# A change to a kernel

A Trainium2 kernel in Tile. Each change is traced through the code before it is run; then its result is given, and at the end why.

## The inputs

From the reference program:

~~~python
D_MODEL = 1024
BATCH = 1
SEQ = 4096
DEPTH = 1
D_MIX = D_MODEL
D_ATTN = D_MIX // 2
D_POOL = D_MIX - D_ATTN
HEAD_DIM = 64
N_Q_HEADS = D_ATTN // HEAD_DIM
N_KV_HEADS = 2
Q_PER_KV = N_Q_HEADS // N_KV_HEADS
D_KV = N_KV_HEADS * HEAD_DIM
WINDOW = 128
BLOCK = 128
N_BUCKETS = 32
MAX_DISTANCE = 128
POOL_WINDOWS = (2, 4, 8, 16)
N_POOL_GROUPS = len(POOL_WINDOWS)
POOL_GROUP = D_POOL // N_POOL_GROUPS
D_IN = 2 * D_ATTN + 2 * D_KV + 2 * D_POOL
EPS = 1e-6
NEG = -1e30
kernel_name = "hymba_bidir_swa_pool_hybrid"
_drawn_inputs = setup_inputs
def setup_inputs(seed: int = 0) -> dict:
    key = jax.random.key(seed)
    ks = jax.random.split(key, 10)
    f32 = jnp.float32
    x = jax.random.normal(ks[0], (BATCH, SEQ, D_MODEL), f32)
    pre_norm_g = 1.0 + 0.05 * jax.random.normal(ks[1], (DEPTH, D_MODEL), f32)
    w_in = jax.random.normal(ks[2], (DEPTH, D_MODEL, D_IN), f32) * D_MODEL ** -0.5
    rel_bias = 0.5 * jax.random.normal(ks[3], (N_BUCKETS, N_Q_HEADS), f32)
    attn_sink = 0.5 * jax.random.normal(ks[4], (DEPTH, N_Q_HEADS), f32)
    pool_w = jax.random.normal(ks[5], (DEPTH, N_POOL_GROUPS, POOL_GROUP, POOL_GROUP), f32) * POOL_GROUP ** -0.5
    pool_scale = 1.0 + 0.1 * jax.random.normal(ks[6], (DEPTH, D_POOL), f32)
    w_out = jax.random.normal(ks[7], (DEPTH, D_MIX, D_MODEL), f32) * D_MIX ** -0.5
    post_norm_g = 1.0 + 0.05 * jax.random.normal(ks[8], (DEPTH, D_MODEL), f32)
    return {"x": x, "pre_norm_g": pre_norm_g, "w_in": w_in, "rel_bias": rel_bias,
            "attn_sink": attn_sink, "pool_w": pool_w, "pool_scale": pool_scale,
            "w_out": w_out, "post_norm_g": post_norm_g}
def setup_inputs(seed=0):
    import zlib
    import numpy as np
    out = dict(_drawn_inputs(seed))
    spreads = {}
    factors = {'attn_sink': 8.0}
    for name, (base, spread) in spreads.items():
        noise = np.random.default_rng([zlib.crc32(name.encode()), seed]).standard_normal(out[name].shape)
        drawn = base * np.exp(spread * noise) if base else spread * noise
        out[name] = __import__('jax').numpy.asarray(drawn.astype(out[name].dtype))
    for name, factor in factors.items():
        out[name] = (out[name] * factor).astype(out[name].dtype)
    return out
~~~

## The kernel

This version passes the check below. Parts that the changes do not touch are left out, as marked.

~~~python
from contextlib import ExitStack
import numpy as np
import concourse.bass as bass
import concourse.tile as tile
from concourse import mybir
from concourse._compat import with_exitstack
F32 = mybir.dt.float32
F16 = mybir.dt.float16
BF16 = mybir.dt.bfloat16
I32 = mybir.dt.int32
AF = mybir.ActivationFunctionType
ALU = mybir.AluOpType
PSUM = bass.MemoryType.PSUM
DRAM = bass.MemoryType.DRAM
P = 128
# ... lines 16 to 18 left out
T = 512
NM = S // T
# ... lines 21 to 44 left out
class Steps:
# ... lines 46 to 67 left out
    def run(self):
# ... lines 69 to 77 left out
        free = dict.fromkeys(("PE", "DVE", "ACT", "POOL", "SP", "NET"), 0.0)
# ... lines 79 to 109 left out
        self.begun, self.end = begun, max(free.values())
        for n in sorted(range(n_steps), key=lambda n: (begun[n], n)):
            _, _, _, fn, args, _, _ = self.steps[n]
            fn(*args)
@with_exitstack
def hybrid_layer(ctx: ExitStack, tc, io, out):
    nc = tc.nc
    ctx.enter_context(nc.allow_low_precision("float16 pairs that carry a float32"))
    const = ctx.enter_context(tc.tile_pool(name="const", bufs=1))
    comm = ctx.enter_context(tc.tile_pool(name="comm", bufs=2))
    dram = ctx.enter_context(tc.tile_pool(name="dram", bufs=1, space=DRAM))
    gemm = ctx.enter_context(tc.tile_pool(name="gemm", bufs=1, space=PSUM))
    XB0 = const.tile([P, 8192], F16, name="xb0")
    XT0 = const.tile([P, 8192], F16, name="xt0")
    XB1 = const.tile([P, 8192], F16, name="xb1")
    NT = const.tile([P, 3 * D], F32, name="nt")
    g_pre = const.tile([P, KT], F32, name="g_pre")
    ones16 = const.tile([P, P], BF16, name="ones16")
    mhalf = const.tile([P, 1], F32, name="mhalf")
    wb_h = XB0[:, : 6 * D].rearrange("p (a k c) -> p a k c", a=6, k=KT)
    wb_l = XT0[:, : 6 * D].rearrange("p (a k c) -> p a k c", a=6, k=KT)
    bias = NT.rearrange("p (h k) -> p h k", h=NH)
    sw = const.tile([P, 18], F32, name="sw")
    sc = const.tile([P, 18], F32, name="sc")
    isc = const.tile([P, 18], F32, name="isc")
    cg = const.tile([P, 8], F32, name="cg")
    uf = const.tile([P, 1], F32, name="uf")
    gaf = const.tile([P, 1], F32, name="gaf")
    gs = const.tile([P, 1], F32, name="gs")
    gh = const.tile([P, 1], F32, name="gh")
    gsc = const.tile([P, KT], F32, name="gsc")
    cg0 = const.tile([P, 4], F32, name="cg0")
    com = const.tile([P, 1], F32, name="com")
    rat = const.tile([P, 2], F32, name="rat")
    invc = const.tile([P, NH], F32, name="invc")
    negc = const.tile([P, NH], F32, name="negc")
    nsink = const.tile([P, NH], F32, name="nsink")
    rowsc = const.tile([P, KT], F32, name="rowsc")
    sigma = const.tile([P, 1], F32, name="sigma")
    epss = const.tile([P, 1], F32, name="epss")
    psc = const.tile([P, 4], F32, name="psc")
    rs_scr = dram.tile([NM, T], F32, name="rs_scr")
    f_row = dram.tile([NH, 512], F32, name="f_row")
    f_scr = dram.tile([NH, FR + 1, NF], F32, name="f_scr")
    x_scr = dram.tile([NU, P, 2, 2, HK, UT], F16, name="x_scr")
    yp_scr = dram.tile([NB, P, 4, P], F32, name="yp_scr")
    ga_scr = dram.tile([NB, P, 4, P], F32, name="ga_scr")
    wb_scr = dram.tile([6, P, 2, D], F16, name="wb_scr")
    w_scr = dram.tile([8, P, 2, HK, 512], F16, name="w_scr")
    def scale_pow(dst, n2, floor, top):
        m2 = comm.tile([P, 1], F32, name="m2", tag="m2")
        nc.vector.tensor_reduce(out=m2, in_=n2, axis=mybir.AxisListType.XY, op=ALU.max)
        scale_of(dst, m2, floor, top)
    def scale_of(dst, m2, floor, top):
        m3 = comm.tile([P, 1], F32, name="m3", tag="m3")
        nc.vector.tensor_scalar(
            out=m3, in0=m2, scalar1=floor, scalar2=2.0 / (top * top), op0=ALU.max, op1=ALU.mult
        )
        m4 = comm.tile([P, 1], F32, name="m4", tag="m4")
        nc.vector.tensor_scalar(
            out=m4.bitcast(I32), in0=m3.bitcast(I32), scalar1=24, scalar2=127,
            op0=ALU.logical_shift_right, op1=ALU.bitwise_xor,
        )
        nc.vector.tensor_scalar(
            out=m4.bitcast(I32), in0=m4.bitcast(I32), scalar1=23, scalar2=None,
            op0=ALU.logical_shift_left,
        )
        src = m4 if dst.shape[-1] == 1 else m4.to_broadcast(list(dst.shape))
        nc.vector.tensor_scalar(out=dst, in0=src, scalar1=2.0**63, scalar2=None, op0=ALU.mult)
    with ExitStack() as actx:
        pa = actx.enter_context(tc.tile_pool(name="pa", bufs=1))
        psa = actx.enter_context(tc.tile_pool(name="psa", bufs=1, space=PSUM))
        GP, UU, GA = range(3)
        XT1 = pa.tile([P, 8192], F16, name="xt1")
        RAW = pa.tile([P, 4, D], F32, name="raw")
        wq = pa.tile([P, 21, 2, 2, HK, P], F16, name="wq")
        ubuf = pa.tile([P, 4, T + 24], F32, name="ubuf")
        sg = pa.tile([P, 4, T + 8], F32, name="sg")
        ident = pa.tile([P, P], F32, name="ident")
        onesf = pa.tile([P, P], F32, name="onesf")
# ... lines 190 to 195 stand in the diff
        yt = [pa.tile([P, T + 24], F32, name=f"yt{i}") for i in range(2)]
        ws = pa.tile([P, T + 24], F32, name="ws")
        pw = ws[:, :T].rearrange("p (j c) -> p j c", j=4)
        turns = dict.fromkeys(("sq", "n2", "wup"), 0)
        def turn(name):
            turns[name] += 1
            return turns[name] % 2
        def operand(tile):
            return tile.rearrange("p (u b v k t) -> p u b v k t", u=2, b=2, v=2, k=HK)
        def flat32(tile):
            return tile.bitcast(F32)
        xb = [operand(XB0), operand(XB1)]
        xt = [t.rearrange("p (o v k t) -> p o v k t", o=4, v=2, k=HK) for t in (XT0, XT1)]
        A11, A12, A21, A22, S1, S2, S3, S4 = range(8)
        slot = {}
        for q, places in ((GP, (4, 5, 6, 7, 6, 3, 20, 2)), (UU, (12, 13, 14, 15, 14, 11, 0, 10)),
                          (GA, (16, 17, 18, 19, 18, 8, 1, 9))):
            for op, i in enumerate(places):
                slot[q, op] = i
        wq32 = wq.bitcast(F32).rearrange("p n v s k c -> p n (v s k c)").rearrange(
            "p n (s c) -> p n s c", s=2
        )
        raws = {GP: wq32[:, 0:4], UU: wq32[:, 8:12],
                GA: RAW.rearrange("p n (s c) -> p n s c", s=2)}
        def raw_keys(q, i):
            if q == GA:
                return [f"RAW{i}"]
            i += 8 * (q == UU)
            return [f"w{i}h", f"w{i}l"]
        def tile_keys(q, si):
            a = si // 2
            return [f"tile{q}.{si}"] + raw_keys(q, 2 * a) + raw_keys(q, 2 * a + 1)
        def quarter_keys(q, i):
            return [f"tile{q}.{2 * (i // 2)}", f"tile{q}.{2 * (i // 2) + 1}"] + raw_keys(q, i)
        T1, T3, T2, T4 = range(4)
        M0, SL = 19.0, 2.65
        M1 = M0 + SL * 24 + 12.0
        EV = 25.0
        def start(m):
            return M1 + SL * 21 * (m - 1)
        st = Steps()
        do = st.add
        def dve(n):
            return 0.1 + n * 0.0012
        def act(n):
            return 0.2 + n * 0.00088
        def pool(n):
            return 0.15 + n * 0.0023
        def ld(key, dst, src, mb, r=(), w=()):
            do("SP", 0.45, key, nc.sync.dma_start, dst, src, r=r, w=w, dma=mb / 0.3)
        def t_scalar(eng, out, in0, s1, op0, s2=None, op1=None):
            if op1 is None:
                eng.tensor_scalar(out=out, in0=in0, scalar1=s1, scalar2=None, op0=op0)
            else:
                eng.tensor_scalar(out=out, in0=in0, scalar1=s1, scalar2=s2, op0=op0, op1=op1)
        V, G, A = nc.vector, nc.gpsimd, nc.scalar
        def tt(eng, out, in0, in1, op):
            eng.tensor_tensor(out=out, in0=in0, in1=in1, op=op)
        def stt(out, in0, scalar, in1, op0, op1):
            V.scalar_tensor_tensor(out=out, in0=in0, scalar=scalar, in1=in1, op0=op0, op1=op1)
        def first_use():
            A.activation(pa.tile([P, 1], F32, name="dummya"), mhalf, AF.Silu)
        def square(m, i, src):
            A.activation(src, src, AF.Square, scale=X_SQ, accum_out=ssq[m % 2][:, i : i + 1])
        def root(m, cs):
            s = ssq[m % 2][:, cs]
            t_scalar(G, s, s, EPS, ALU.add)
            tt(G, rs4[:, cs], s, mhalf.to_broadcast(list(s.shape)), ALU.pow)
        do("DVE", 0.3, -9, lambda: V.memset(mhalf, -0.5), w=["mhalf"])
        do("DVE", 0.3, -9, lambda: V.memset(ones16, 1.0), w=["ones"])
        do("POOL", 0.3, -9, lambda: G.memset(onesf, 1.0), w=["onesf"])
        do("ACT", 1.6, -9, first_use, r=["mhalf"])
        x_blk = [io["x"][b * P : (b + 1) * P, :] for b in range(NB)]
        xT = io["xT"].rearrange("(b k p) (m t) -> k p b m t", b=2, p=P, t=T)
        def w_src(si):
            return io["w_a"][si]
        def w_load(q, i, key):
            dst = raws[q][:, 2 * (i // 2) : 2 * (i // 2) + 2, i % 2]
            src = w_src((A_GP if q == GP else A_GA) + i).rearrange("p (k g) c -> p k (g c)", k=2)
            ld(key, dst, src, 0.5, w=[f"tile{q}.{i}"])
        row_t = {}
        def row_load():
            row_t["b"] = pa.tile([32, NH], F32, name="rbias")
            nc.sync.dma_start(row_t["b"], io["rel_bias"])
            row_t["o"] = yt[0][:32, :T]
            nc.sync.dma_start(row_t["o"], io["onehot"])
        def row_prod():
            row_t["p"] = psa.tile([NH, 512], F32, name="fp", tag="n20")
            nc.tensor.matmul(row_t["p"], row_t["b"], row_t["o"], start=True, stop=True)
        def row_keep():
            row_t["s"] = row_t["o"][:NH]
            A.copy(row_t["s"], row_t["p"])
        def row_store():
            nc.sync.dma_start(f_row, row_t["s"])
        do("SP", 0.9, -4.5, row_load, w=["row", "yt0"], dma=0.3)
        n0 = flat32(XB1).rearrange("p (k u b t) -> p k u b t", k=HK, u=2, b=2)
        bc = {}
        def tok(u):
            return slice(u * UT, u * UT + UT)
        for u in range(2):
            for c in range(HK):
                ld(-9 + 5.5 * u + 0.1 * c, n0[:, c, u], io["x0"][u, c], 0.25, w=[f"n0.{c}.{u}"])
            if u == 0:
                ld(-8.65, g_pre, io["g_pre"], 0.02, w=["gpre"])
                ld(-8.64, ident, io["ident"], 0.06, w=["ident"])
            for i in range(2):
                w_load(GP, 2 * u + i, -8 + 4 * u)
        def spread_tile(n, tag):
            return psa.tile([P, n], F32, name=f"sp{n}", tag=f"wup{tag}")
        def gain_most():
            g2 = comm.tile([P, KT], F32, name="g2", tag="g2")
            m2 = comm.tile([P, 1], F32, name="m2", tag="m2")
            tt(V, g2, g_pre, g_pre, ALU.mult)
            V.tensor_reduce(out=m2, in_=g2, axis=mybir.AxisListType.X, op=ALU.max)
            bc["m"] = m2
        def gain_spread():
            bc["g"] = spread_tile(P, 0)
            nc.tensor.matmul(bc["g"], bc["m"].to_broadcast([P, P]), ident, start=True, stop=True)
        def gain_scale():
            m2 = comm.tile([P, 1], F32, name="m2", tag="m2")
            V.tensor_reduce(out=m2, in_=bc.pop("g"), axis=mybir.AxisListType.X, op=ALU.max)
            scale_of(gs, m2, 1e-30, H_SCALE)
            t_scalar(V, gsc, g_pre, gs, ALU.mult)
            t_scalar(V, gh, gs, 1.0 / H_SCALE, ALU.mult)
        do("DVE", 0.5, -6, gain_most, r=["gpre"], w=["gmost"])
        def turn_over(n):
            t = psa.tile([P, 2, 2 * P], F32, name=f"idle{n}", tag="v")
            for _ in range(n):
                nc.tensor.matmul(t[:, 0, :P], ones16, ones16, start=True, stop=True,
                                 skip_group_check=True)
        do("PE", 5.5, -9, turn_over, 52, r=["ones"], w=["bankv", "turned"])
        do("PE", 0.3, -6, gain_spread, r=["ident", "gmost", "turned"], w=["bc", "spread0"])
        do("PE", 2.3, -6, turn_over, 40, r=["ones", "spread0"], w=["bankv"])
        do("DVE", 1.4, -6, gain_scale, r=["gpre"], w=["gs", "bc"])
        xsq = NT[:, : 2 * D].rearrange("p (k b t) -> p k b t", k=HK, b=2)
        def first_square(c):
            A.activation(xsq[:, c], n0[:, c, 0], AF.Square, scale=X_SQ)
        def first_add(c, d):
            tt(V, xsq[:, d], xsq[:, d], xsq[:, c], ALU.add)
        def first_fold():
            tt(V, xsq[:, 3, 0], xsq[:, 3, 0], xsq[:, 3, 1], ALU.add)
        def first_sum():
            bc["s"] = spread_tile(2, 1)
            for i in range(2):
                nc.tensor.matmul(
                    bc["s"][:, i : i + 1], xsq[:, 3, 0, i * P : (i + 1) * P], onesf[:, 0:1],
                    start=(i == 0), stop=True, skip_group_check=True,
                )
        def first_eps():
            t_scalar(V, ssq[0][:, 0:2], bc.pop("s"), EPS, ALU.add)
        def first_root(cs):
            tt(G, rs4[:, cs], ssq[0][:, cs], mhalf.to_broadcast([P, 2]), ALU.pow)
        def bc_new():
            bc[0] = psa.tile([P, T], F32, name="bc0", tag="wup0")
        def spread(m, i):
            nc.tensor.matmul(
                bc[m][:, i * P : (i + 1) * P], rs4[:, i : i + 1].to_broadcast([P, P]), ident,
                start=True, stop=True, skip_group_check=True,
            )
        def spread_all(m):
# ... lines 356 to 363 stand in the diff
                rows, rs_scr[m].rearrange("(o t) -> o t", o=1).to_broadcast([P, T])
            )
        def n_view(m, c):
            return NT[:, (c % 2) * D : (c % 2 + 1) * D].rearrange("p (b t) -> p b t", b=2)
        def norm(m, c, b):
            n = n_view(m, c)[:, b]
            k = HK * b + c
            stt(n, n, gsc[:, k : k + 1], bc[m], ALU.mult, ALU.mult)
        def norm_half(c, u):
            for b in range(2):
                n, k = n0[:, c, u, b], HK * b + c
                stt(n, n, gsc[:, k : k + 1], bc[0][:, tok(u)], ALU.mult, ALU.mult)
        def b_out(m, c, v, u=None):
            x = xb[m % 2][:, :, :, v, c, :]
            return x.rearrange("p u b t -> p b u t") if u is None else x[:, u]
        def b_in(m, c, u=None):
            if u is not None:
                return n0[:, c, u]
            return n_view(m, c).rearrange("p b (u t) -> p b u t", u=2)
        LOW0 = ((), ())
        def b_high(m, c, u=None):
            A.copy(b_out(m, c, 0, u), b_in(m, c, u))
        def b_low(m, c, u=None):
            tt(G if u is not None and c in LOW0[u] else V, b_out(m, c, 1, u), b_in(m, c, u), b_out(m, c, 0, u), ALU.subtract)
        ts = NT[:, 2 * D : 3 * D].rearrange("p (o t) -> p o t", o=4)
        def t_sums(m, c, eng):
            n = b_in(m, c)
            tt(eng, ts[:, 0:2], n[:, :, 1], n[:, 0], ALU.subtract)
            tt(eng, ts[:, 2], n[:, 1, 1], ts[:, 0], ALU.subtract)
            tt(eng, ts[:, 3], n[:, 1, 0], ts[:, 2], ALU.subtract)
        def t_out(m, c, v):
            return xt[m % 2][:, :, v, c, :]
        def t_high(m, c):
            A.copy(t_out(m, c, 0), ts)
        def t_low(m, c):
            tt(V, t_out(m, c, 1), ts, t_out(m, c, 0), ALU.subtract)
        do("POOL", 0.01, -4, bc_new, w=["bc"])
        for c in range(HK):
            do("ACT", act(512), -5 + 0.1 * c, first_square, c,
               r=[f"n0.{c}.0"], w=[f"xsq{c}"])
        for c, d in ((0, 1), (2, 3), (1, 3)):
            do("DVE", dve(512), -4, first_add, c, d, r=[f"xsq{c}"], w=[f"xsq{d}"])
        do("DVE", dve(256), -4, first_fold, w=["xsq3"])
        do("PE", 0.5, -4, first_sum, r=["onesf", "xsq3"], w=["wup1", "summed"])
        do("DVE", 0.2, -4, first_eps, w=["wup1", "ssq0"])
        do("POOL", 0.8, -3, first_root, slice(0, 2), r=["mhalf", "ssq0"], w=["rs0"])
        for i, t, k in ((2, xn1, "xn"), (3, NT[:, 2 * D : 3 * D], "ts")):
            ld(-2.5 + 0.1 * i, t, x_blk[i], 0.5, w=[k])
            do("ACT", 1.3, 14 + 0.1 * i, square, 0, i, t, w=[k, f"ssq0.{i}"])
        do("POOL", 1.0, -3, root, 0, slice(2, 4), r=["mhalf", "ssq0.2", "ssq0.3"], w=["rs1"])
        for u in range(2):
            for i in (2 * u, 2 * u + 1):
                do("PE", 0.3, -3, spread, 0, i, r=["ident", f"rs{u}", "bc"], w=[f"bc{i}"])
            k = (9.4, 19.5)[u]
            for c in range(HK):
                do("DVE", 0.85, k + 0.5 * c, norm_half, c, u,
                   r=["gs"] + [f"bc{i}" for i in (2 * u, 2 * u + 1)],
                   w=[f"n0.{c}.{u}"])
                do("ACT", act(512), k + 0.5 * c + 0.1, b_high, 0, c, u, r=[f"n0.{c}.{u}"],
                   w=[f"xb0.{c}.{u}h"])
                e, us = ("POOL", 1.4) if c in LOW0[u] else ("DVE", dve(512))
                do(e, us, k + 0.5 * c + 0.2, b_low, 0, c, u,
                   r=[f"n0.{c}.{u}", f"xb0.{c}.{u}h"], w=[f"xb0.{c}.{u}l"])
        for i in range(4):
            w_load(GA, i, 10 + 0.1 * i)
        n0s = [f"n0.{c}.{h}" for c in range(HK) for h in range(2)]
        def x_operands(m, c, key, eng):
            b = m % 2
            n = f"n{0 if m == 0 else 1}.{c if m == 0 else c % 2}"
            more = n0s if m == 1 else []
            if m:
                do("ACT", act(D), key, b_high, m, c, r=[n], w=[f"xb{b}.{c}h"] + more)
                do("DVE", dve(D), key + 0.5, b_low, m, c, r=[n, f"xb{b}.{c}h"], w=[f"xb{b}.{c}l"])
            e = G if eng == "POOL" else V
            us = pool(512) + 2 * pool(256) if eng == "POOL" else dve(512) + 2 * dve(256)
            do(eng, us, key, t_sums, m, c, e, r=[n], w=["ts"])
            do("ACT", act(D), key + 0.2, t_high, m, c, r=["ts"], w=[f"xt{b}.{c}h"])
            do("DVE", dve(D), key + 0.5, t_low, m, c, r=["ts", f"xt{b}.{c}h"], w=[f"xt{b}.{c}l"])
        n2_t = {}
        def w_square(raw, z):
# ... lines 444 to 489 left out
        def sum_weights(q, scale, group, key, step, eng, again=False):
# ... lines 491 to 514 left out
        for i, op, key in ((0, A11, 9.5), (1, A12, 12.5)):
# ... lines 516 to 530 left out
        for i, op, key in ((2, A21, 16.0), (3, A22, 17.0)):
# ... lines 532 to 574 left out
        cc = [pa.tile([P, 2, 2 * P], F32, name=f"cc{i}") for i in range(5)]
# ... lines 576 to 582 left out
        def plain(q, base):
            ops = {(0, 0): A11, (0, 1): A12, (1, 0): A21, (1, 1): A22}
            for n, (a, h) in enumerate(((0, 0), (1, 0), (0, 1), (1, 1))):
# ... lines 586 to 604 left out
                else:
# ... lines 606 to 609 left out
                    do("SP", 0.9, t + 1.0, ga_out, 0, a, h, cc[i], r=[f"cc{i}"], dma=0.9)
# ... lines 611 to 613 left out
        def quad(m, q, g):
# ... lines 615 to 646 left out
            def after(slot, c, ck, a, h):
# ... lines 648 to 651 left out
                else:
                    do("ACT", act(512) + 0.1, base + SL * slot + 1.0 - EV,
                       lambda: silu(c, c, a, GA), r=extra[q], w=[ck])
                    do("SP", 0.9, base + SL * slot + 2.0, ga_out, m, a, h, c, r=[ck], dma=0.9)
# ... lines 656 to 676 left out
            else:
# ... lines 678 to 680 left out
                do("SP", 0.9, base + SL * 9 + 1.0, ga_out, m, 1, 0, c, r=[ck], dma=0.9)
# ... lines 682 to 699 left out
            if m == NM - 1:
                e = cur[:, o + T : o + T + 8]
                tt(V, e, e, edge[:, j, 8:16], ALU.mult)
            stt(t[:, :K], cur[:, o : o + K], 1.0 / w, u[:, 8 : 8 + K], ALU.mult, ALU.subtract)
        def span_k(m):
            return (8 if m == 0 else 0), T + 8 * (m == NM - 1)
        def pool_gate(m, j):
            a, b = span_k(m)
            t = yt[j % 2][:, a:b]
            tt(G, t, t, sg[:, j, a:b], ALU.mult)
        def pool_store(m, j):
            t, b = yt[j % 2], m * BPM
            if m:
                nc.sync.dma_start(yp_scr[b - 1, :, j, P - 8 :], t[:, 0:8])
            nc.sync.dma_start(
                yp_scr[b : b + 3, :, j, :].rearrange("b p t -> p b t"),
                t[:, 8 : 8 + 3 * P].rearrange("p (b t) -> p b t", b=3),
            )
            n = P if m == NM - 1 else P - 8
            nc.sync.dma_start(yp_scr[b + 3, :, j, :n], t[:, 8 + 3 * P : 8 + 3 * P + n])
        def pooling(m, key):
            for j in range(4):
                a = j // 2
                yk = f"yt{j % 2}"
                do("DVE", (j + 2) * 0.73, key + 2.5 * j, pool_tile, m, j,
                   r=[f"u{a}0", f"u{a}1", "edge", "uh"], w=[yk, "ws"])
                do("POOL", pool(T), key + 2.5 * j + 2, pool_gate, m, j,
                   r=[f"sg{a}0", f"sg{a}1", "sh"], w=[yk])
                do("SP", 1.6, key + 2.5 * j + 4, pool_store, m, j, r=[yk], dma=0.9)
            if m < NM - 1:
                do("DVE", 0.2, key + 11, lambda: V.tensor_copy(ubuf[:, :, :16], ubuf[:, :, T : T + 16]),
                   r=[f"u{a}{h}" for a in range(2) for h in range(2)], w=["uh"])
                do("DVE", 0.2, key + 13, lambda: V.tensor_copy(sg[:, :, :8], sg[:, :, T : T + 8]),
                   r=[f"sg{a}{h}" for a in range(2) for h in range(2)], w=["sh"])
        for u in range(2):
            do("SP", 0.45, 60 + u, lambda u=u: nc.sync.dma_start(x_scr[u], xb[0][:, u]),
               r=[f"xb0.{c}.{h}{v}" for c in range(HK) for h in range(2) for v in "hl"], dma=3.5)
        norms(range(24, 28), 28, [tile_view(GA, i) for i in range(4)],
              [tile_keys(GA, i) for i in range(4)], "a4", slice(4, 8))
        def ga_flags():
            w_gates(cg[:, 4:8], slice(4, 8))
            t_scalar(V, gaf, sc[:, 4:5], GA_EVAC * H_SCALE, ALU.mult)
        do("DVE", 0.4, 46, ga_flags, r=["swa4"], w=["swga4"])
        plain_weights(GA, (sw[:, 4:5],) * 2, ("a4",) * 2, (32, 34, 40, 42))
        ld(9, pw, io["pool_w"].rearrange("j p c -> p j c"), 0.25, w=["ws"])
        wut = flat32(XT0).rearrange("p (j c) -> p j c", j=4)
        def u_prod(j, half):
            pp = n2_t["up", j, half] = psa.tile(
                [P, 4, P], F32, name=f"wup{j}_{half}", tag=f"wup{half}"
            )
            for k in range(4):
                kk = half * 4 + k
                nc.tensor.matmul(
                    pp[:, k], wut[:, j, kk * P : (kk + 1) * P], pw[:, j], start=True, stop=True
                )
        def u_square(j, half, z):
            A.activation(
                sqt[z][:, half * 512 : half * 512 + 512].rearrange("p (k c) -> p k c", k=4),
                n2_t["up", j, half], AF.Square,
            )
        def u_keep(j, half):
            dst = raws[UU][:, 2 * (j // 2) + half, j % 2].rearrange("p (k c) -> p k c", k=4)
            A.copy(dst, n2_t["up", j, half])
        bcs = [f"bc{i}" for i in range(4)]
        U0 = 36.0
        b = turn("n2")
        for j in range(4):
            ld(9.5 + 0.1 * j, wut[:, j], io["w_uT"][j], 0.5, w=[f"wut{j}"])
            z = turn("sq")
            for half in range(2):
                t = U0 + 4 * j + 2 * half
                do("PE", 1.0, t, u_prod, j, half, r=["ws", f"wut{j}"], w=[f"wup{half}"] + bcs)
                do("ACT", act(512), t + 1.2, u_square, j, half, z, r=[f"wup{half}"], w=[f"sqt{z}"])
                do("ACT", act(512), t + 1.2, u_keep, j, half, r=[f"wup{half}"],
                   w=[f"tile{UU}.{j}{half}"])
            do("PE", 0.5, U0 + 4 * j + 5, w_norm, z, "u4", j, 4, b, r=["ones", f"sqt{z}"],
               w=[f"n2{b}"])
        for j in range(4):
            do("DVE", 0.01, U0, lambda: None, r=[f"tile{UU}.{j}{half}" for half in range(2)],
               w=[f"tile{UU}.{j}"])
        do("DVE", 1.5, U0 + 18, w_scale, "u4", slice(8, 12), r=["gs"], w=[f"n2{b}", "swu4", "u4"])
        plain_weights(UU, (sw[:, 8:9],) * 2, ("u4",) * 2, (52, 54, 60, 62))
        def pads():
            V.memset(ubuf[:, :, 0:16], 0.0)
            V.memset(ubuf[:, :, T + 16 : T + 24], 0.0)
        do("DVE", 0.3, 30, pads, w=["uh", "u00", "u01", "u10", "u11"])
        ld(40, edge.rearrange("p a b -> p (a b)"),
           io["edge"].rearrange("(o a) -> o a", o=1).to_broadcast([P, 64]), 0.05, w=["edge"])
        plain(GA, M0 + SL * 8 + 2)
        plain(UU, M0 + SL * 16 + 8)
        sum_weights(GP, com, "gc", M1 - 16, 3.0, "DVE", True)
        sum_weights(UU, sw[:, 8:9], "u4", M1 + 8, 3.0, "DVE")
        sum_weights(GA, sw[:, 4:5], "a4", M1 + 27, 3.0, "DVE")
# ... lines 793 to 799 stand in the diff
                t = key - 9 - early + 3 * i if m > 1 else 20 + i
                ld(t - 3, xn, x_blk[BPM * m + i], 0.5, w=[k])
                do("ACT", 1.3, t, square, m, i, xn, w=[k, f"ssq{m % 2}.{i}"])
            do("POOL", 1.0, key + 3 - early, root, m, slice(0, 4), r=[f"ssq{m % 2}.{i}" for i in range(4)] + ["mhalf"],
               w=["rs4", "rs0", "rs1"])
            if m < MS:
                spread_key = f"wup{m % 2}"
# ... lines 807 to 816 stand in the diff
                ld(k - 9, n_view(m, c), xT[c][:, :, m], 0.5,
                   w=[n] + ([f"xsq{i}" for i in range(HK)] if m == 1 and c < 2 else []))
                for h in range(2):
                    do("DVE", dve(512), k + h, norm, m, c, h, r=["gs", spread_key], w=[n])
                x_operands(m, c, k + 2, "DVE")
            if m < NM - 1:
                for u in range(2):
                    do("SP", 0.45, key + 55 + 4 * u,
                       lambda u=u: nc.sync.dma_start(x_scr[2 * m + u], xb[b][:, u]),
                       r=xkeys(m, "b"), dma=3.5)
        total = pa.tile([P, KT], F32, name="total")
        def total_square(z, src, j, scale=1.0):
            A.activation(sqt[z], src, AF.Square, scale=scale, accum_out=total[:, j : j + 1])
        def total_norm(name, cols, b):
            n2_t[name] = psa.tile([P, cols.stop - cols.start], F32, name=f"tn{name}", tag=f"n2{b}")
            nc.tensor.matmul(n2_t[name], onesf, total[:, cols], start=True, stop=True)
        def total_scale(name, cols):
            scale_of(sw[:, cols], n2_t.pop(name), 1e-20, W_SCALE)
            t_scalar(V, sc[:, cols], sw[:, cols], gh, ALU.mult)
            V.reciprocal(isc[:, cols], sc[:, cols])
        def wb_steps(j, key):
            s = 2 * (j % 2)
            raw, stage = RAW[:, s], RAW[:, s + 1].bitcast(F16).rearrange("p (v c) -> p v c", v=2)
            rk, sk = f"RAW{s}", f"RAW{s + 1}"
            si = SB + j
            ld(key - 6, raw, io["w_b"][j].rearrange("p k c -> p (k c)"), 0.5, w=[rk])
            if j == B_V:
                norms([key], key + 2, [raw], [[rk]], f"b{j}", slice(si, si + 1))
            else:
                z, b = turn("sq"), turn("n2")
                do("ACT", act(D) + 0.2, key, total_square, z, raw, j, r=[rk], w=[f"sqt{z}", f"tot{j}"])
                do("PE", 0.1, key + 0.5, total_norm, j, slice(j, j + 1), b, r=["onesf", f"tot{j}"],
                   w=[f"n2{b}"])
                do("DVE", 1.3, key + 2, total_scale, j, slice(si, si + 1), r=["gs"],
                   w=[f"n2{b}", f"swb{j}"])
            do("ACT", act(D), key + 4,
               lambda: A.activation(stage[:, 0], raw, AF.Copy, scale=sw[:, si : si + 1]),
               r=[rk, f"swb{j}"], w=[sk])
            do("DVE", dve(D), key + 6,
               lambda: stt(stage[:, 1], raw, sw[:, si : si + 1], stage[:, 0], ALU.mult,
                           ALU.subtract),
               r=[rk, f"swb{j}"], w=[sk])
            do("SP", 0.45, key + 8, lambda: nc.sync.dma_start(wb_scr[j], stage), r=[sk],
               w=[f"wbs{j}"], dma=1.8)
        def bias_rows():
            nc.sync.dma_start(
                f_scr,
                f_row.rearrange("h (o f) -> h o f", o=1).to_broadcast([NH, FR + 1, NF]),
            )
        def row_steps(key):
            do("SP", 0.45, key, row_store, r=["yt0"], w=["frow"], dma=0.1)
            do("SP", 0.45, key + 10, bias_rows, r=["frow"], w=["fscr"], dma=4.0)
        def bias_load():
            f0 = f_scr[0:1, 0, :]
            for p0 in range(0, P, FR):
                nc.sync.dma_start(
                    bias[p0 : p0 + FR],
                    bass.AP(
                        tensor=f0.tensor, offset=f0.offset + P - 1 - p0,
                        ap=[[NF - 1, FR], [(FR + 1) * NF, NH], [1, 3 * P]],
                    ),
                )
        def mask_load():
            row_t["m"] = sqt[0].bitcast(F32)[:, : 3 * P]
            nc.sync.dma_start(row_t["m"], io["mask"])
        def sink_load():
            row_t["sk"] = pa.tile([P, NH], F32, name="sk")
            nc.sync.dma_start(
                row_t["sk"], io["sink"].rearrange("(o a) -> o a", o=1).to_broadcast([P, NH])
            )
            nc.sync.dma_start(psc, io["pool_scale"])
        def bias_scales():
            t_scalar(V, nsink, row_t["sk"], -1.0, ALU.mult)
            for h in range(NH):
                q = SB + B_Q + h % 4
                hs, qs, ks = slice(h, h + 1), slice(q, q + 1), slice(SB + B_K, SB + B_K + 1)
                tt(V, invc[:, hs], sc[:, qs], sc[:, ks], ALU.mult)
                tt(V, negc[:, hs], isc[:, qs], isc[:, ks], ALU.mult)
            t_scalar(V, invc, invc, 2.0**-5, ALU.mult)
            t_scalar(V, negc, negc, -(2.0**5), ALU.mult)
        def bias_head(h):
            stt(bias[:, h], bias[:, h], invc[:, h : h + 1], row_t["m"], ALU.mult, ALU.add)
        def bias_steps(key):
            do("SP", 1.8, key, bias_load, r=["fscr"], w=["n1.0", "n1.1", "ts"], dma=5.0)
            do("SP", 0.45, key + 1, mask_load, w=["mask", "sqt0"], dma=0.6)
# ... lines 902 to 917 left out
        def out_steps(key):
            do("SP", 0.9, key - 10, sink_load, w=["sinks"], dma=0.2)
# ... lines 920 to 945 left out
        def wo_keep(k, i, o, key, n):
# ... lines 947 to 950 left out
            do("SP", 1.8, key + 2, wo_store, k, o, stage, r=sk, dma=1.8)
# ... lines 952 to 975 left out
        for m in range(1, NM):
# ... lines 977 to 992 left out
            if m == NM - 2:
                lasts = xkeys(m, "b") + xkeys(m, "t")
                for j in range(6):
                    do("SP", 0.9, start(NM - 1) + 10 + 2 * j, wb_load, j, r=[f"wbs{j}"], w=lasts,
# ... lines 997 to 999 left out
        with tc.manual_schedule(engines={E.PE, E.DVE, E.Activation, E.Pool, E.SP}):
# ... lines 1001 to 1443 left out
    V, G = nc.vector, nc.gpsimd
# ... lines 1445 to 1693 left out
    with tc.manual_schedule(engines={E.PE, E.DVE, E.Activation, E.Pool, E.SP}):
# ... lines 1695 to 1725 left out
    key = np.arange(3 * P)[None, :] - P - np.arange(P)[:, None]
# ... lines 1727 to 1759 left out
~~~

## The check

Each version is built for the chip and then run in the instruction-level simulator with its race detector on. The run must end, and the outputs must be finite and agree with the reference within bounds. A version can fail by a data race, a semaphore race, a deadlock, NaN or inf, wrong values, a read of memory that it has not written, or a refusal by the build. The simulator fills memory that was never written with NaN and refuses most reads of bytes that still belong to an earlier tile. Tile gives a tile its slot at its first write; tiles of one tag take their slots in the order in which the code first writes them, while other ready work may be reordered; a deadlock over slots is found when the kernel is built.

## Change 1, to the kernel above

~~~diff
--- before.py
+++ after.py
@@ -190,6 +190,7 @@
         edge = pa.tile([P, 4, 16], F32, name="edge")
         rs4 = pa.tile([P, 4], F32, name="rs4")
         rows = pa.tile([P, T], F32, name="rows")
+        turned = [pa.tile([P, 32], F32, name=f"turned{i}") for i in range(2)]
         xn1 = pa.tile([P, D], F32, name="xn")
         sqt = [pa.tile([P, D], BF16, name=f"sq{i}") for i in range(2)]
         ssq = [pa.tile([P, 4], F32, name=f"ssq{i}") for i in range(2)]
@@ -356,8 +357,15 @@
             bc[m] = psa.tile([P, T], F32, name=f"bc{m}", tag=f"wup{m % 2}")
             for i in range(4):
                 spread(m, i)
+        def rows_turn(m):
+            V.tensor_copy(turned[0][:, :4], rs4)
+            V.transpose(out=turned[1], in_=turned[0])
         def rows_store(m):
-            nc.sync.dma_start(rs_scr[m].rearrange("(i p) -> p i", i=4), rs4)
+            for i in range(4):
+                nc.sync.dma_start(
+                    rs_scr[m, i * P : (i + 1) * P].rearrange("(r c) -> r c", c=32),
+                    turned[1][i::32, :],
+                )
         def rows_load(m):
             bc[m] = rows
             nc.sync.dma_start(
@@ -793,7 +801,7 @@
         MS = 3
         def prepare(m):
             key = start(m) - 55
-            early = 16 * (m >= MS)
+            early = 20 * (m >= MS)
             b = m % 2
             for i in range(4):
                 xn, k = (xn1, "xn") if m > 1 or i % 2 == 0 else (NT[:, 2 * D : 3 * D], "ts")
@@ -807,10 +815,11 @@
                 do("PE", 1.2, key + 5, spread_all, m, r=["rs4", "ident"], w=[spread_key])
             else:
                 spread_key = "rsp"
-                do("SP", 0.6, key - 12, rows_store, m, r=["rs4"], w=["rs_scr"])
+                do("DVE", 0.5, key - 12, rows_turn, m, r=["rs4"], w=["turned"])
+                do("SP", 1.8, key - 12, rows_store, m, r=["turned"], w=["rs_scr"])
                 do("NET", 12.0, key - 12, lambda: None, w=["rs_scr"])
                 do("SP", 0.45, key - 8, rows_load, m, r=["rs_scr"], w=["rsp"])
-                do("NET", 7.0, key - 8, lambda: None, w=["rsp"])
+                do("NET", 8.0, key - 8, lambda: None, w=["rsp"])
             for c in range(HK):
                 k = key + 14 + 9 * c
                 n = f"n1.{c % 2}"
~~~

### Trace

**Step 1. The hunks in order.**
- Hunk 1 adds two SBUF tiles in `pa` (bufs=1), `turned0` and `turned1`, each [128, 32] F32, which is 128 bytes per partition.
- Hunk 2 adds `rows_turn(m)`, a VectorE copy of `rs4` into `turned[0][:, :4]` followed by a VectorE transpose of the whole of `turned[0]` into `turned[1]`. It also replaces the single DMA in `rows_store` with four DMAs from `turned[1][i::32, :]` to quarters of `rs_scr[m]`.
- Hunk 3 changes `early` from 16 to 20 for m >= 3.
- Hunk 4 adds a DVE step for `rows_turn`, makes the store step read key "turned", changes its cost to 1.8, and changes a NET cost from 7.0 to 8.0.
- No PSUM bank and no explicit semaphore is touched.

**Step 2. Does the new index map put each value in the right place?**
- Before, `rs_scr[m].rearrange("(i p) -> p i", i=4)` received `rs4`, so token i*128 + p received `rs4[p, i]`.
- After, the VectorE transpose works on 32×32 blocks, as the Trainium skill's Vector engine page states. A [128, 32] operand is therefore four blocks, one per 32 partitions.
- In block r, `turned[1][32r + i, c] = turned[0][32r + c, i]`, which is `rs4[32r + c, i]` for i < 4.
- The store for i takes partitions i, 32+i, 64+i and 96+i, so its source is [4, 32]. Its destination is `rs_scr[m, i*128:(i+1)*128]` seen as r, c with c=32, also [4, 32]. Element (r, c) lands at token 128i + 32r + c with value `rs4[32r + c, i]`.
- At i=0, r=0, c=5 this is token 5 from `rs4[5, 0]`. At i=2, r=1, c=0 it is token 288 from `rs4[32, 2]`. At i=3, r=3, c=31 it is token 511 from `rs4[127, 3]`.
- All 512 tokens are covered once, and the mapping equals the old one.

**Step 3. Are the DMA operands legal?**
- The source steps 32 partitions in its leading dim and then runs along 32 contiguous floats. The partition move is in dim 0, which is the dim from which a DMA takes its partition.
- Each run is 128 bytes. Four DMAs of four rows are slow but well under any descriptor limit.
- The destination is contiguous DRAM. No fault appears in shape or bounds.

**Step 4. Who writes each byte that the transpose reads?**
- `V.transpose(out=turned[1], in_=turned[0])` has no slice, so it reads columns 0 to 31 on all 128 partitions.
- The only writer of `turned[0]` is `V.tensor_copy(turned[0][:, :4], rs4)`, which covers columns 0 to 3. `rs4` is [128, 4], so the copy cannot cover more.
- Columns 4 to 31 are 28 floats, or 112 bytes per partition.
- Could an initialization elsewhere fill them? The tile list is new in hunk 1, and no later hunk adds a memset or any other write to `turned[0]`. The left-out lines are the same in both versions, so they cannot name a Python list that did not exist before the change.
- The "turned" in `w=["bankv", "turned"]` for `turn_over` is a scheduling key on a PE step that writes a PSUM tile tagged "v". It writes nothing in this SBUF tile.
- Could the bytes carry earlier data? `turned0` is its own tile with its own name in a bufs=1 pool, and no other printed tile shares its tag. If its place had been used by a closed pool, those bytes would belong to an earlier tile, and reading them is refused as well. Otherwise they are simulator-filled NaN.
- At the first call, m=3 (MS = 3, NM = 4096/512 = 8), the transpose therefore reads 112 unwritten bytes on every partition. The calls for m=4 to m=7 repeat this, since the copy still fills only four columns.

**Step 5. Does the unused part excuse the read?**
- The unwritten columns go to rows 4 to 31 of each block in `turned[1]`. The stores take only rows 0 to 3 of each block.
- The values that reach `rs_scr` are then the good ones, and the final output would be finite if the transpose were allowed to run. A transpose is a move and mixes no elements.
- The check, however, names a read of unwritten memory as a failure by itself, and the transpose instruction performs it. Filtering rows afterwards does not remove the read.

**Step 6. Ordering of the added steps.**
- The two VectorE instructions are a write and a read of the same tile on one engine. The Trainium skill warns that the pipeline drain does not make a same-engine read-after-write safe. Both go through a Tile tile, whose tracked dependencies supply the wait.
- The four DMAs read `turned[1]` after the transpose. The next m's transpose overwrites it after those reads, again through tracked accesses to one tile. The step keys agree: `w=["turned"]`, then `r=["turned"]`.
- `rows_load` reads all of `rs_scr[m]`. The four stores write disjoint quarters of that tracked DRAM tile, so the load depends on all four.
- `rs4` is overwritten by the next `root` only after the copy. The former DMA reader has simply become a VectorE reader.
- The body of `Steps.add` and most of `run` are left out, but the steps call the functions in an order that respects these keys.

**Step 7. Timing constants and space.**
- With `early` = 20, `root` gets key − 17 in place of key − 13, ahead of the turn at key − 12. The x loads move to key − 32, guarded by key "xn".
- These numbers change planned order only. The NET entries call `lambda: None`.
- Space grows by 256 bytes per partition. The total cannot be formed from the printed lines, and the growth is small.

**Step 8. Weighing.**
The index map, DMA shapes and ordering hold. The one fault is certain on every schedule: at m=3, `V.transpose` reads columns 4 to 31 of `turned[0]`, which nothing writes. The same event might be labelled as NaN on the way, because the fill is NaN, but the unwritten read comes first. A pass remains possible only if the simulator lets a pure move carry unwritten bytes that never reach an output. The forecast is a failure by a read of unwritten memory.

Verdict before the run: it reads memory that it has not written, or goes out of bounds (chance of passing: 14 in 100).

### Result

The version read memory that it had not written, or went out of bounds.

~~~text
RuntimeError: Attempt to read data for sbuf tensor turned0_116 (id: 42) accessed memory that's partially uninitialized
~~~

## Trying a fix

Step 4 found this fault: `turned0_116` in the message is `turned[0]`, partially uninitialized because `rows_turn` copies 4 of its 32 columns before the full-tile transpose. The other 28 need one write before the first call; a memset of the tile where it is created supplies it, and later copies leave them intact.

~~~diff
--- before.py
+++ after.py
@@ -192,4 +192,5 @@
         rows = pa.tile([P, T], F32, name="rows")
         turned = [pa.tile([P, 32], F32, name=f"turned{i}") for i in range(2)]
+        nc.vector.memset(turned[0], 0.0)
         xn1 = pa.tile([P, D], F32, name="xn")
         sqt = [pa.tile([P, D], BF16, name=f"sq{i}") for i in range(2)]
~~~

The memset writes all 32 columns before any recorded step runs, so each transpose reads written bytes: four from `rs4`, the rest zero. Tile orders memset, copy and transpose through `turned[0]`. It adds no bytes. The remaining risk is a second fault hidden so far: the four strided stores, the partition stride of `turned[1][i::32, :]`, or the total space. The index map was recounted and holds, so a pass is likely. Chance of passing: 87 in 100.

The patched version passed the check.

The passing run confirms that the one memset closes the unwritten read, with stores and space as they stand; the patched version was not run on a chip. It defines the bytes, adds one VectorE instruction and gives up no part of the change. The values sent to `rs_scr` stay the same, since no store takes the rows in which the 28 columns land; the memset therefore satisfies the check and alters nothing that the kernel puts out. The forecast's "written bytes: four from `rs4`" should read four columns, which are 16 bytes per partition.

## Why change 1 failed

The rule is the check's own: a VectorE instruction may read only written memory, over its whole operand, whatever later becomes of the result. Before the change `rows_store` sent `rs4` itself, a [128, 4] tile that `root` fills over `slice(0, 4)`, so no wider operand was read. By the code's index map and the Vector engine page's independent 32×32 blocks, leftover bytes on a chip would land in rows that no DMA sends (not run on a chip).

The trace in hindsight. The forecast was right, and step 4 decided it. Its count of 112 bytes per partition, its calls at m = 3 to 7, step 2's token 288 from `rs4[32, 2]` and step 7's growth of 256 bytes hold when recounted. Step 5's doubt, whether discarding the rows excuses the read, is settled by the message: it does not. Step 6 leaned on left-out lines for the step order, as it says itself; the pass of the patched version bears that order out for this build. Step 7's key − 32 holds only for the first x load, i = 0; with `3 * i` the others come at key − 29, key − 26 and key − 23, which does not bear on the fault.

To carry over. When a narrow result is moved into a wider tile so that a whole-block VectorE instruction such as its 32×32 transpose can read it, compare the columns written with the columns read; the simulator refuses the unwritten remainder even if its output is discarded.
